# PSUM tile rotation in the branch gates, engine choice for the gated split, side-work cost estimate, and interleaving of the layer-boundary norm steps with the first projection unit

A Trainium2 kernel in Tile, reviewed for correctness before it was run.

## The reference

~~~python
import math
import numpy as np
import jax
import jax.numpy as jnp
from jax import lax
D_MODEL = 1024
BATCH = 1
SEQ = 1024
DEPTH = 2
GRID_W = 64
CTX_LEN = 256
HEAD_DIM = 64
D_CONV = 512
CONV_K = 31
NA_HEADS = 8
NA_MAX_ROWS = 8
NA_COLS = 16
WA_HEADS = 8
WA_KV_HEADS = 2
WA_WINDOW = 128
WA_BLOCK = 128
ROPE_BASE = 10000.0
EPS = 1e-6
D_NA = NA_HEADS * HEAD_DIM
D_WA = WA_HEADS * HEAD_DIM
D_WA_KV = WA_KV_HEADS * HEAD_DIM
SPLIT_SIZES = (2 * D_CONV, D_CONV, D_NA, D_NA, D_NA, D_NA, D_WA, D_WA_KV, D_WA_KV, D_WA, 3 * D_MODEL)
D_IN = sum(SPLIT_SIZES)
SPLIT_POINTS = tuple(int(v) for v in np.cumsum(SPLIT_SIZES)[:-1])
SPLIT_STARTS = (0,) + SPLIT_POINTS
kernel_name = 'hybrid_conv_natten_swa_prefix_dit_block'
def rms_norm(x, g):
    xf = x.astype(jnp.float32)
    y = xf * lax.rsqrt(jnp.mean(xf * xf, axis=-1, keepdims=True) + EPS)
    return (y * g.astype(jnp.float32)).astype(x.dtype)
def layer_norm(x, g, b):
    xf = x.astype(jnp.float32)
    mu = jnp.mean(xf, axis=-1, keepdims=True)
    var = jnp.mean(jnp.square(xf - mu), axis=-1, keepdims=True)
    y = (xf - mu) * lax.rsqrt(var + EPS)
    return (y * g.astype(jnp.float32) + b.astype(jnp.float32)).astype(x.dtype)
def depthwise_conv(x, w, b):
    y = lax.conv_general_dilated(
        x, w[:, None, :].astype(x.dtype), window_strides=(1,),
        padding=[(CONV_K // 2, CONV_K // 2)],
        dimension_numbers=('NWC', 'WIO', 'NWC'),
        feature_group_count=x.shape[-1])
    return y + b
def conv_branch(u_glu, u_gate, conv_w, conv_b, ln_g, ln_b, w_proj):
    a = u_glu[..., :D_CONV] * jax.nn.sigmoid(u_glu[..., D_CONV:])
    a = depthwise_conv(a, conv_w, conv_b)
    a = jax.nn.silu(layer_norm(a, ln_g, ln_b))
    return (a * jax.nn.silu(u_gate)) @ w_proj
def split_heads(t, n):
    return t.reshape(t.shape[0], t.shape[1], n, HEAD_DIM)
def rotate(x, pos):
    half = x.shape[-1] // 2
    inv = ROPE_BASE ** (-jnp.arange(half, dtype=jnp.float32) / half)
    ang = pos.astype(jnp.float32)[:, None] * inv[None, :]
    cos = jnp.cos(ang)[None, :, None, :]
    sin = jnp.sin(ang)[None, :, None, :]
    x1 = x[..., :half].astype(jnp.float32)
    x2 = x[..., half:].astype(jnp.float32)
    return jnp.concatenate([x1 * cos - x2 * sin, x1 * sin + x2 * cos], axis=-1).astype(x.dtype)
def axial_rope(t, row_pos, col_pos):
    half = HEAD_DIM // 2
    return jnp.concatenate([rotate(t[..., :half], row_pos), rotate(t[..., half:], col_pos)], axis=-1)
def sink_softmax(s, sink):
    m = jnp.maximum(jnp.max(s, axis=-1, keepdims=True), sink)
    e = jnp.exp(s - m)
    return e / (jnp.sum(e, axis=-1, keepdims=True) + jnp.exp(sink - m))
def context_attention(q, k, v, sink):
    s = jnp.einsum('bqkgd,bnkd->bkgqn', q, k).astype(jnp.float32) * HEAD_DIM ** -0.5
    if sink is None:
        p = jax.nn.softmax(s, axis=-1)
    else:
        p = sink_softmax(s, sink.astype(jnp.float32)[None, :, :, None, None])
    o = jnp.einsum('bkgqn,bnkd->bqkgd', p.astype(v.dtype), v)
    return o.reshape(o.shape[0], o.shape[1], -1)
def neighbourhood_attention(q, k, v, k_ctx, v_ctx, rpb):
    B, S = q.shape[0], q.shape[1]
    rows = S // GRID_W
    kr = min(NA_MAX_ROWS, rows)
    scale = HEAD_DIM ** -0.5
    grid = (B, rows, GRID_W, NA_HEADS, HEAD_DIM)
    qg, kg, vg = q.reshape(grid), k.reshape(grid), v.reshape(grid)
    col_start = np.clip(np.arange(GRID_W) - NA_COLS // 2, 0, GRID_W - NA_COLS)
    col_idx = col_start[:, None] + np.arange(NA_COLS)[None, :]
    col_off = col_idx - np.arange(GRID_W)[:, None] + (NA_COLS - 1)
    rpb_cols = rpb[:, :, col_off]
    def row_fn(i):
        rs = jnp.clip(i - kr // 2, 0, rows - kr)
        q_i = lax.dynamic_index_in_dim(qg, i, axis=1, keepdims=False)
        k_w = lax.dynamic_slice_in_dim(kg, rs, kr, axis=1)[:, :, col_idx]
        v_w = lax.dynamic_slice_in_dim(vg, rs, kr, axis=1)[:, :, col_idx]
        row_off = rs + jnp.arange(kr) - i + (NA_MAX_ROWS - 1)
        bias = jnp.transpose(rpb_cols[:, row_off], (0, 2, 1, 3)).astype(jnp.float32)
        s_w = jnp.einsum('bjhd,brjchd->bhjrc', q_i, k_w).astype(jnp.float32) * scale + bias[None]
        s_c = jnp.einsum('bjhd,bnhd->bhjn', q_i, k_ctx).astype(jnp.float32) * scale
        s = jnp.concatenate([s_w.reshape(B, NA_HEADS, GRID_W, kr * NA_COLS), s_c], axis=-1)
        p = jax.nn.softmax(s, axis=-1).astype(v.dtype)
        p_w = p[..., :kr * NA_COLS].reshape(B, NA_HEADS, GRID_W, kr, NA_COLS)
        o = (jnp.einsum('bhjrc,brjchd->bjhd', p_w, v_w)
             + jnp.einsum('bhjn,bnhd->bjhd', p[..., kr * NA_COLS:], v_ctx))
        return o
    out = lax.map(row_fn, jnp.arange(rows))
    return jnp.moveaxis(out, 0, 1).reshape(B, S, NA_HEADS * HEAD_DIM)
def window_attention(q, k, v, k_ctx, v_ctx, sink):
    B, S = q.shape[0], q.shape[1]
    G = WA_HEADS // WA_KV_HEADS
    nb = S // WA_BLOCK
    span = WA_BLOCK + 2 * WA_WINDOW
    scale = HEAD_DIM ** -0.5
    qb = q.reshape(B, nb, WA_BLOCK, WA_KV_HEADS, G, HEAD_DIM)
    pad = ((0, 0), (WA_WINDOW, WA_WINDOW), (0, 0), (0, 0))
    kp = jnp.pad(k, pad)
    vp = jnp.pad(v, pad)
    rel = (jnp.arange(span) - WA_WINDOW)[None, :] - jnp.arange(WA_BLOCK)[:, None]
    in_window = jnp.abs(rel) <= WA_WINDOW
    sink_b = sink.astype(jnp.float32).reshape(1, WA_KV_HEADS, G, 1, 1)
    def block_fn(n):
        start = n * WA_BLOCK
        q_n = lax.dynamic_index_in_dim(qb, n, axis=1, keepdims=False)
        k_n = lax.dynamic_slice_in_dim(kp, start, span, axis=1)
        v_n = lax.dynamic_slice_in_dim(vp, start, span, axis=1)
        kpos = start - WA_WINDOW + jnp.arange(span)
        valid = in_window & ((kpos >= 0) & (kpos < S))[None, :]
        s_w = jnp.einsum('bqkgd,bskd->bkgqs', q_n, k_n).astype(jnp.float32) * scale
        s_w = jnp.where(valid, s_w, -jnp.inf)
        s_c = jnp.einsum('bqkgd,bnkd->bkgqn', q_n, k_ctx).astype(jnp.float32) * scale
        p = sink_softmax(jnp.concatenate([s_w, s_c], axis=-1), sink_b).astype(v.dtype)
        o = (jnp.einsum('bkgqs,bskd->bqkgd', p[..., :span], v_n)
             + jnp.einsum('bkgqn,bnkd->bqkgd', p[..., span:], v_ctx))
        return o
    out = lax.map(block_fn, jnp.arange(nb))
    return jnp.moveaxis(out, 0, 1).reshape(B, S, WA_HEADS * HEAD_DIM)
def merge_branches(a_glu, a_gate, o_na, n_gate, o_wa, w_gate, merge,
                   conv_w, conv_b, cln_g, cln_b, w_proj_a, w_proj_b, w_proj_c, w_o):
    y_a = conv_branch(a_glu, a_gate, conv_w, conv_b, cln_g, cln_b, w_proj_a)
    y_b = (o_na * jax.nn.silu(n_gate)) @ w_proj_b
    y_c = (o_wa * jax.nn.silu(w_gate)) @ w_proj_c
    g_a, g_b, g_c = jnp.split(merge, 3, axis=-1)
    y = jax.nn.sigmoid(g_a) * y_a + jax.nn.sigmoid(g_b) * y_b + jax.nn.sigmoid(g_c) * y_c
    return y @ w_o
def context_kv(hc, w_in_l):
    st = SPLIT_STARTS
    nk, nv = jnp.split(hc @ w_in_l[:, st[3]:st[5]], 2, axis=-1)
    wk, wv = jnp.split(hc @ w_in_l[:, st[7]:st[9]], 2, axis=-1)
    return nk, nv, wk, wv
def setup_inputs(seed: int = 0) -> dict:
    key = jax.random.key(seed)
    ks = jax.random.split(key, 24)
    L = DEPTH
    def nrm(k, shape, s):
        return jax.random.normal(k, shape, jnp.float32) * s
    return {
        'x': nrm(ks[0], (BATCH, SEQ, D_MODEL), 1.0),
        'c': nrm(ks[1], (BATCH, D_MODEL), 1.0),
        'ctx': nrm(ks[2], (BATCH, CTX_LEN, D_MODEL), 1.0),
        'c_ctx': nrm(ks[3], (D_MODEL,), 1.0),
        'norm_g': 1.0 + nrm(ks[4], (L, D_MODEL), 0.02),
        'w_ada': nrm(ks[5], (L, D_MODEL, 3 * D_MODEL), 0.5 * D_MODEL ** -0.5),
        'b_ada': nrm(ks[6], (L, 3 * D_MODEL), 0.02),
        'w_in': nrm(ks[7], (L, D_MODEL, D_IN), D_MODEL ** -0.5),
        'conv_w': nrm(ks[8], (L, CONV_K, D_CONV), CONV_K ** -0.5),
        'conv_b': nrm(ks[9], (L, D_CONV), 0.02),
        'cln_g': 1.0 + nrm(ks[10], (L, D_CONV), 0.02),
        'cln_b': nrm(ks[11], (L, D_CONV), 0.02),
        'w_proj_a': nrm(ks[12], (L, D_CONV, D_MODEL), D_CONV ** -0.5),
        'na_q_norm': 1.0 + nrm(ks[13], (L, HEAD_DIM), 0.02),
        'na_k_norm': 1.0 + nrm(ks[14], (L, HEAD_DIM), 0.02),
        'na_rpb': nrm(ks[15], (L, NA_HEADS, 2 * NA_MAX_ROWS - 1, 2 * NA_COLS - 1), 0.1),
        'w_proj_b': nrm(ks[16], (L, D_NA, D_MODEL), D_NA ** -0.5),
        'wa_q_norm': 1.0 + nrm(ks[17], (L, HEAD_DIM), 0.02),
        'wa_k_norm': 1.0 + nrm(ks[18], (L, HEAD_DIM), 0.02),
        'wa_sink': nrm(ks[19], (L, WA_HEADS), 1.0),
        'w_proj_c': nrm(ks[20], (L, D_WA, D_MODEL), D_WA ** -0.5),
        'w_o': nrm(ks[21], (L, D_MODEL, D_MODEL), D_MODEL ** -0.5),
    }
def reference(x, c, ctx, c_ctx, norm_g, w_ada, b_ada, w_in, conv_w, conv_b, cln_g, cln_b,
              w_proj_a, na_q_norm, na_k_norm, na_rpb, w_proj_b, wa_q_norm, wa_k_norm,
              wa_sink, w_proj_c, w_o):
    B, S, _ = x.shape
    N = ctx.shape[1]
    G = WA_HEADS // WA_KV_HEADS
    t = jnp.arange(S)
    row_pos = t // GRID_W
    col_pos = t % GRID_W
    for l in range(DEPTH):
        update_ctx = l < DEPTH - 1
        mod = jax.nn.silu(c) @ w_ada[l] + b_ada[l]
        mod_c = jax.nn.silu(c_ctx) @ w_ada[l] + b_ada[l]
        shift, scale, gate = jnp.split(mod[:, None, :], 3, axis=-1)
        shift_c, scale_c, gate_c = jnp.split(mod_c[None, None, :], 3, axis=-1)
        h = rms_norm(x, norm_g[l]) * (1.0 + scale) + shift
        hc = rms_norm(ctx, norm_g[l]) * (1.0 + scale_c) + shift_c
        (a_glu, a_gate, nq, nk, nv, n_gate, wq, wk, wv, w_gate, merge) = jnp.split(
            h @ w_in[l], SPLIT_POINTS, axis=-1)
        if update_ctx:
            cp = jnp.split(hc @ w_in[l], SPLIT_POINTS, axis=-1)
            nck, ncv, wck, wcv = cp[3], cp[4], cp[7], cp[8]
        else:
            nck, ncv, wck, wcv = context_kv(hc, w_in[l])
        nk_c = rms_norm(split_heads(nck, NA_HEADS), na_k_norm[l])
        nv_c = split_heads(ncv, NA_HEADS)
        wk_c = rms_norm(split_heads(wck, WA_KV_HEADS), wa_k_norm[l])
        wv_c = split_heads(wcv, WA_KV_HEADS)
        o_na = neighbourhood_attention(
            rms_norm(split_heads(nq, NA_HEADS), na_q_norm[l]),
            rms_norm(split_heads(nk, NA_HEADS), na_k_norm[l]),
            split_heads(nv, NA_HEADS), nk_c, nv_c, na_rpb[l])
        o_wa = window_attention(
            axial_rope(rms_norm(split_heads(wq, WA_HEADS), wa_q_norm[l]), row_pos, col_pos),
            axial_rope(rms_norm(split_heads(wk, WA_KV_HEADS), wa_k_norm[l]), row_pos, col_pos),
            split_heads(wv, WA_KV_HEADS), wk_c, wv_c, wa_sink[l])
        y = merge_branches(a_glu, a_gate, o_na, n_gate, o_wa, w_gate, merge,
                           conv_w[l], conv_b[l], cln_g[l], cln_b[l],
                           w_proj_a[l], w_proj_b[l], w_proj_c[l], w_o[l])
        x_new = x + gate * y
        if update_ctx:
            (ac_glu, ac_gate, ncq, _, _, nc_gate, wcq, _, _, wc_gate, merge_c) = cp
            q_na_c = rms_norm(split_heads(ncq, NA_HEADS), na_q_norm[l])[:, :, :, None, :]
            oc_na = context_attention(q_na_c, nk_c, nv_c, None)
            q_wa_c = rms_norm(split_heads(wcq, WA_HEADS), wa_q_norm[l]).reshape(
                B, N, WA_KV_HEADS, G, HEAD_DIM)
            oc_wa = context_attention(q_wa_c, wk_c, wv_c, wa_sink[l].reshape(WA_KV_HEADS, G))
            yc = merge_branches(ac_glu, ac_gate, oc_na, nc_gate, oc_wa, wc_gate, merge_c,
                                conv_w[l], conv_b[l], cln_g[l], cln_b[l],
                                w_proj_a[l], w_proj_b[l], w_proj_c[l], w_o[l])
            ctx = ctx + gate_c * yc
        x = x_new
    return x
_drawn_inputs = setup_inputs
def setup_inputs(seed=0):
    import zlib
    import numpy as np
    out = dict(_drawn_inputs(seed))
    spreads = {}
    factors = {'ctx': 4.247,
     'norm_g': 8.0,
     'b_ada': 5.991,
     'conv_b': 8.0,
     'cln_g': 8.0,
     'cln_b': 8.0,
     'na_q_norm': 8.0,
     'na_k_norm': 8.0,
     'na_rpb': 8.0,
     'wa_q_norm': 8.0,
     'wa_k_norm': 8.0,
     'wa_sink': 8.0}
    for name, (base, spread) in spreads.items():
        noise = np.random.default_rng([zlib.crc32(name.encode()), seed]).standard_normal(out[name].shape)
        drawn = base * np.exp(spread * noise) if base else spread * noise
        out[name] = jnp.asarray(drawn.astype(out[name].dtype))
    for name, factor in factors.items():
        out[name] = (out[name] * factor).astype(out[name].dtype)
    return out
~~~

## The kernel before

This version passed the check below.

Parts that the change does not touch are left out, as marked.

~~~python
from contextlib import ExitStack
import numpy as np
import concourse.bass as bass
import concourse.tile as tile
from concourse import mybir
from concourse._compat import with_exitstack
F32 = mybir.dt.float32
F32R = mybir.dt.float32r
I32 = mybir.dt.int32
AF = mybir.ActivationFunctionType
ALU = mybir.AluOpType
AX = mybir.AxisListType
PSUM = bass.MemoryType.PSUM
DRAM = bass.MemoryType.DRAM
L = 2
D = 1024
S = 1024
NC = 256
T = S + NC
EPS = 1e-6
NEG = -3.0e38
FILL_NS = (1975.0, 2300.0)
FIRST_NS = 8000.0
SHARE = (0.8, 0.6)
LOAD_AT = 0
SWITCH_NS = 0.0
BUILD_AT = ((0, 1), (0, 1))
ORDER = ("u1", "u2", "u3", "u4", "g0", "u5", "g1", "g2", "g3")
WF = 4
RF = 2
WU = 8
RU = 5
CVA = 2
END_NS = 4000.0
TL = 2
SOLO = 4
KC = 8
UW = 384
UC = 320
TAPS = 31
CPAD = 15
VP = 8
GROUPS = ((0, 512), (512, 512), (1024, 256))
# ... lines 44 to 53 left out
):
# ... lines 55 to 57 left out
    const = ctx.enter_context(tc.tile_pool(name="const", bufs=1))
    hpool = ctx.enter_context(tc.tile_pool(name="hpool", bufs=1))
    ps_mm = ctx.enter_context(tc.tile_pool(name="ps_mm", bufs=2, space=PSUM))
    ps_s = ctx.enter_context(tc.tile_pool(name="ps_s", bufs=1, space=PSUM))
    ps_t = ctx.enter_context(tc.tile_pool(name="ps_t", bufs=1, space=PSUM))
    ps_pv = ctx.enter_context(tc.tile_pool(name="ps_pv", bufs=1, space=PSUM))
    ps_tr = ctx.enter_context(tc.tile_pool(name="ps_tr", bufs=1, space=PSUM))
    dram = ctx.enter_context(tc.tile_pool(name="dram", bufs=1, space=DRAM))
    c_t = const.tile([128, KC, 2], F32, name="c_t")
    nc.sync.dma_start(out=c_t, in_=cc)
    ident = const.tile([128, 128], F32, name="ident")
    nc.sync.dma_start(out=ident, in_=ident_in)
    ones = const.tile([128, 128], F32, name="ones")
    nc.vector.memset(ones, 1.0)
    sc_t = const.tile([128, KC, 2], F32, name="sc_t")
# ... lines 73 to 75 left out
    small = ctx.enter_context(tc.tile_pool(name="small", bufs=1))
    sp = ctx.enter_context(tc.tile_pool(name="sp", bufs=1))
    x1_d = dram.tile([KC, 128, T], F32, name="x1_d")
    glu_d = dram.tile([4, 128, T], F32, name="glu_d")
    cv_d = dram.tile([4, 128, T], F32, name="cv_d")
    mg_d = {br: dram.tile([KC, 128, T], F32, name=f"mg_{br}_d") for br in "abc"}
    act_d = {br: dram.tile([4, 128, T], F32, name=f"act_{br}_d") for br in "abc"}
    v_d = [[dram.tile([T, 256 if u < 4 else 128], F32, name=f"v_d{l}{u}") for u in range(6)] for l in range(L)]
    qk_d = [[dram.tile([T, 256 if u < 4 else UC], F32, name=f"qk_d{l}{u}") for u in range(6)] for l in range(L)]
# ... lines 85 to 87 left out
    def rsqrt(pool, v, y, tag, bufs):
        shape = list(v.shape)
        a = pool.tile(shape, F32, tag=tag, bufs=bufs, name="rs_a")
        nc.vector.tensor_scalar(a.bitcast(I32), v.bitcast(I32), 1, None, ALU.logical_shift_right)
        nc.vector.tensor_scalar(y.bitcast(I32), a.bitcast(I32), -1, 0x5F3759DF - (1 << 31), ALU.mult, ALU.add)
        for _ in range(3):
            nc.vector.scalar_tensor_tensor(a, y, 0.5, v, ALU.mult, ALU.mult)
            nc.vector.tensor_tensor(a, a, y, ALU.mult)
            nc.vector.scalar_tensor_tensor(y, a, 1.5, y, ALU.subtract, ALU.mult)
    mods = []
    for l in range(L):
        m = const.tile([128, 24, 2], F32, name=f"mod{l}")
        mods.append(m)
    def load_layer_consts(l):
        t = {}
        def ld(nm, src, shape):
            t[nm] = const.tile(shape, F32, tag="lc_" + nm, bufs=2, name=f"lc_{nm}{l}")
# ... lines 105 to 118 left out
        t["kg"] = const.tile([128, 1], F32, tag="lc_kg", bufs=2, name=f"kg{l}")
# ... lines 120 to 122 left out
    def ada_load(l, j0, pool):
        src = w_ada[l].rearrange("(k p) n -> p k n", p=128)
        ws = []
        for k in range(0, KC, 2):
            w = pool.tile([128, 2, 512], F32, tag="ada", bufs=5, name="w_ada_t")
# ... lines 128 to 130 left out
    def ada_row(ws, ps, pool):
# ... lines 132 to 135 left out
        row = pool.tile([2, 512], F32, tag="ada_r", bufs=2, name="ada_row")
        nc.vector.tensor_copy(row, ps[0:2, :])
        return row
    def ada_turn(l, lc, j0, row):
        pt = ps_tr.tile([128, 512], F32, tag="tr", name="ada_pt")
# ... lines 141 to 146 left out
    def ada_blocks(items, pool):
        late = []
        def sums():
            while late:
                l, lc, j0, ncol, av = late.pop(0)
                pt = ps_tr.tile([128, 512], F32, tag="tr", name="ada_sum")
                for j in range(2):
                    for c in range(ncol):
                        nc.tensor.matmul(
                            pt[:, 2 * j + c:2 * j + c + 1], lhsT=av[:, c, j * 128:(j + 1) * 128], rhs=ones[:, 0:1],
                            start=True, stop=True
                        )
                nc.vector.tensor_tensor(
                    mods[l][:, j0:j0 + 2, 0:ncol], pt[:, 0:4].rearrange("p (j c) -> p j c", c=2)[:, :, 0:ncol],
                    lc["b_ada"][:, j0:j0 + 2, None].to_broadcast([128, 2, ncol]), ALU.add,
                )
        for l, lc, j0 in items:
            src = w_ada[l].rearrange("(k p) n -> p k n", p=128)
            ncol = 1 if l == L - 1 and j0 >= 16 else 2
            acc = pool.tile([128, 512], F32, tag="acc0", bufs=2, name="ada_acc")
            av = acc.rearrange("p (c n) -> p c n", c=2)
            for k0 in range(0, KC, 2):
                w = pool.tile([128, 512], F32, tag="acc1", bufs=2, name="w_ada_s")
                wv = w.rearrange("p (k n) -> p k n", k=2)
                nc.sync.dma_start(out=wv, in_=src[:, k0:k0 + 2, j0 * 128:j0 * 128 + 256])
                for k in range(k0, k0 + 2):
                    for c in range(ncol):
                        s = sc_t[:, k, c:c + 1]
                        if k == 0:
                            nc.vector.tensor_scalar(av[:, c], wv[:, 0], s, None, ALU.mult)
                        else:
                            nc.vector.scalar_tensor_tensor(
                                av[:, c], wv[:, k - k0], s, av[:, c], ALU.mult, ALU.add
                            )
                yield 2 * ncol * 490.0
                if k0 == 4:
                    sums()
            late.append((l, lc, j0, ncol, av))
        yield 6000.0
        sums()
    def gain_cols(l, lc, g, k0, nk):
        nc.vector.scalar_tensor_tensor(
            g[:, k0:k0 + nk], mods[l][:, 8 + k0:8 + k0 + nk, :], 1.0,
            lc["norm_g"][:, k0:k0 + nk, None].to_broadcast([128, nk, 2]), ALU.add, ALU.mult
        )
    def split_tiles(gi):
        n = GROUPS[gi][1]
        hh = hpool.tile([128, KC, n], F32R, tag=f"hh{gi}", name=f"hh{gi}")
        hl = hpool.tile([128, KC, n], F32R, tag=f"hl{gi}", name=f"hl{gi}")
        return hh, hl
    class Norm:
        def __init__(self, gi, pool, bufs=2):
            self.gi, self.pool, self.n = gi, pool, GROUPS[gi][1]
            self.acc = pool.tile([128, 512], F32, tag=("acc0", "acc1")[gi % 2], bufs=bufs, name="sqa")[:, 0:self.n]
        def add(self, x, k):
            if k == 0:
                nc.scalar.activation(self.acc, x, AF.Square)
                return
            sq = self.pool.tile([128, 512], F32, tag="t", bufs=3, name="sq")
            nc.scalar.activation(sq[:, 0:self.n], x, AF.Square)
            nc.vector.tensor_tensor(self.acc, self.acc, sq[:, 0:self.n], ALU.add)
        def steps(self, l, xt, g):
            n, gi, pool = self.n, self.gi, self.pool
            nb = n // 128
            ps = ps_tr.tile([128, 512], F32, tag="tr", name="ss_ps")
# ... lines 212 to 215 left out
            v = small.tile([128, 4], F32, tag="nv", bufs=2, name="n_var")[:, 0:nb]
            r = small.tile([128, 4], F32, tag="nr", bufs=2, name="n_rstd")[:, 0:nb]
            nc.vector.tensor_scalar(v, ps[:, 0:nb], 1.0 / D, EPS, ALU.mult, ALU.add)
            rsqrt(small, v, r, "na", 2)
            dg = pool.tile([128, 512], F32, tag="t", bufs=3, name="diag")
            for j in range(nb):
                nc.gpsimd.tensor_scalar(dg[:, j * 128:(j + 1) * 128], ident, r[:, j:j + 1], 1.0, ALU.mult, ALU.mult)
            yield
            ps = ps_tr.tile([128, 512], F32, tag="tr", name="sr_ps")
# ... lines 225 to 230 left out
            for k in range(KC):
# ... lines 232 to 234 left out
                nc.vector.scalar_tensor_tensor(
                    hl[:, k, :], xt[:, k, :], shift, f32(hh[:, k, :]), ALU.add, ALU.subtract
                )
                yield
    def unit_weights(src, pa):
        return [unit_chunk(src, k, pa) for k in range(KC)]
    def unit_chunk(src, k, pa, pool=None):
        n = src.shape[2]
        raw = pa.tile([128, UW], F32, tag="ru", bufs=RU, name="ru")
        nc.sync.dma_start(out=raw[:, 0:n], in_=src[:, k, :])
        if pool is None:
            w = pa.tile([128, 2, UW], F32R, tag="wu", bufs=WU, name="wu")
        else:
            w = pool.tile([128, 2, UW], F32R, tag="wv", bufs=2, name="wu_b")
        nc.scalar.activation(w[:, 0, 0:n], raw[:, 0:n], AF.Copy)
        nc.vector.tensor_tensor(w[:, 1, 0:n], raw[:, 0:n], f32(w[:, 0, 0:n]), ALU.subtract)
        return w
    def wa_rope(v, t, pool, tab):
        nh = v.shape[1]
        r1 = pool.tile([128, 160], F32, tag="r1", bufs=1, name="r1")
        r2 = pool.tile([128, 160], F32, tag="r2", bufs=1, name="r2")
# ... lines 256 to 259 left out
        for e in range(2):
            cs, sn = tab[:, 8 if e else t, 0, :], tab[:, 8 if e else t, 1, :]
            nc.gpsimd.tensor_tensor(a1, vv[:, :, e], cs[:, None, None, :].to_broadcast(bc), ALU.mult)
            nc.gpsimd.tensor_tensor(a2, vv[:, :, e], sn[:, None, None, :].to_broadcast(bc), ALU.mult)
            nc.gpsimd.tensor_tensor(vv[:, :, e, 0], a1[:, :, 0], a2[:, :, 1], ALU.subtract)
            nc.gpsimd.tensor_tensor(vv[:, :, e, 1], a1[:, :, 1], a2[:, :, 0], ALU.add)
    class Unit:
        def __init__(self, l, u, pa, st):
# ... lines 268 to 270 left out
            self.ss = sp.tile([128, 10, 5], F32, tag="ss", bufs=2, name="ss")
            self.rstd = sp.tile([128, 10, 5], F32, tag="rstd", bufs=3, name="rstd")
# ... lines 273 to 291 left out
        def out(self, t, ps):
# ... lines 293 to 297 left out
            sq = pa.tile([128, UC], F32, tag="sq", bufs=1, name="usq")
# ... lines 299 to 302 left out
            stg = pa.tile([128, UC], F32, tag="stg", bufs=2, name="stg")
# ... lines 304 to 313 left out
            vt = pa.tile([128, 2, 2, 64], F32R, tag="vr", bufs=2, name="vr")
            nv = 2 if na else 1
            pv = ps[:, nqk:UW].rearrange("p (a d) -> p a d", d=64)
            nc.scalar.activation(vt[:, 0:nv, 0, :], pv, AF.Copy)
            nc.vector.tensor_tensor(vt[:, 0:nv, 1, :], pv, f32(vt[:, 0:nv, 0, :]), ALU.subtract)
            self.late.append((
                v_d[l][u][t * 128:(t + 1) * 128, :], f32(vt[:, 0:nv]).rearrange("p a b d -> p (a b d)")
            ))
        def close(self):
            self.send()
            nh = self.nh
            var = sp.tile([128, 10, 5], F32, tag="var", bufs=1, name="var")
# ... lines 326 to 328 left out
    def project_unit(l, u, h, pa, st, ws=None, unit=None, begin=0):
# ... lines 330 to 333 left out
        for t in range(begin, 10):
            ps = mm_tile("u_ps")
            for k in range(KC):
                ns = unit.chunk(t, k, ws[k], h, ps)
# ... lines 338 to 342 left out
    def transposed(src, gi, na):
        t0, nt = ((0, 4), (4, 4), (8, 2))[gi]
        ps = ps_tr.tile([128, 512], F32, tag="tr", name="t_ps")
# ... lines 346 to 351 left out
    GT = ((0, 4), (4, 8), (8, 10))
# ... lines 353 to 359 left out
    def build_head(l, st, u, pb, half, na, kload=None, qload=None, scale=None):
# ... lines 361 to 364 left out
        if kload:
            nm = pb.tile([128, 10, 128], F32, tag="nm", bufs=1, name="nrm")
            for o in (0, 64):
                nc.sync.dma_start(out=nm[:, :, o:o + 64], in_=src[:, :, kload[0]:kload[0] + 64])
            kh = pb.tile([128, T], F32R, tag="kh", bufs=2, name="kh")
            kl = pb.tile([128, T], F32R, tag="kl", bufs=2, name="kl")
            def norm_k(gi):
                a, b = GT[gi]
                nc.gpsimd.tensor_tensor(
                    nm[:, a:b, :], nm[:, a:b, :], rstd[:, a:b, kload[1]:kload[1] + 1].to_broadcast([128, b - a, 128]),
                    ALU.mult
                )
            def turn_k(gi):
# ... lines 378 to 381 left out
                nc.scalar.activation(hi, ps, func, scale=scale)
                nc.vector.scalar_tensor_tensor(lo, ps, scale, f32(hi), ALU.mult, ALU.subtract)
            st["k"] = (kh, kl)
            parts += [(norm_k, turn_k, gi) for gi in range(3)]
        if qload:
            st["nmq"] = pb.tile([128, 10, 128], F32, tag="nmq", bufs=1, name="nrmq")
            nc.sync.dma_start(out=st["nmq"][:, 0:nqt, :], in_=src[:, 0:nqt, qload[0]:qload[0] + 128])
        nmq = st["nmq"]
        qt = pb.tile([128, T], F32R, tag="qst", bufs=2, name="qst")
        st["q"] = qt
        def norm_q(gi):
            if qload:
                a, b = GT[gi]
                v = nmq[:, a:b, :].rearrange("p t (h d) -> p t h d", d=64)
                nc.gpsimd.tensor_tensor(
                    v, v, rstd[:, a:b, qload[1]:qload[1] + 2, None].to_broadcast([128, b - a, 2, 64]), ALU.mult
                )
        def turn_q(gi):
            o, n = GROUPS[gi]
            ps, hi, lo = ordered(na, gi, transposed(nmq, gi, na)[64 * half:64 * half + 64, 0:n], qt[0:64], qt[64:128])
            nc.scalar.activation(hi, ps, AF.Copy)
            nc.vector.tensor_tensor(lo, ps, f32(hi), ALU.subtract)
        parts += [(norm_q, turn_q, gi) for gi in range(3 if l == 0 else 2)]
        yield
# ... lines 406 to 411 left out
    def na_build(l, head, st, lc, pb, hs):
        u, hd = head // 2, head % 2
        vc = pb.tile([128, 2, 128], F32R, tag="vc", bufs=2, name="vc")
# ... lines 415 to 420 left out
    def na_tiles(l, head, lc, pb, hs, bias_t, mask_t):
# ... lines 422 to 426 left out
        for n2 in range(5 if l == 0 else 4):
# ... lines 428 to 432 left out
            for i in range(2):
                n = 2 * n2 + i
                if n < 8:
                    b0, b1 = max(n - 1, 0), min(n + 2, 8)
                    w = (b1 - b0) * 128
                    for b in range(b0, b1):
                        if b not in vl:
                            vl[b] = pb.tile([128, 128], F32R, tag="vp", bufs=VP, name="vp")
# ... lines 441 to 453 left out
    def wa_tiles(l, head, st, lc, pb, hs, mask_t):
        kk, qt = hs["kk"], hs["qt"]
        src = v_d[l][4 + head // 4].rearrange("(t p) c -> p t c", p=128)
        if head % 4 == 0:
            vc = pb.tile([128, 2, 128], F32R, tag="vc", bufs=2, name="wvc")
# ... lines 459 to 463 left out
        for n2 in range(5 if l == 0 else 4):
            pair = [None, dst[:, n2 * 256:(n2 + 1) * 256].rearrange("p (g x) -> p g x", g=2), False]
            for i in range(2):
                n = 2 * n2 + i
                if n < 8:
                    b0, b1 = max(n - 1, 0), min(n + 2, 8)
                    w = (b1 - b0) * 128
                    for b in range(b0, b1):
                        if b not in wv:
                            wv[b] = pb.tile([128, 128], F32R, tag="vp", bufs=VP, name="wv")
# ... lines 474 to 484 left out
    class Tile:
# ... lines 486 to 490 left out
        def scores(self):
            w, pb, k0 = self.w, self.pb, self.b0 * 128
            q = self.qt[:, self.q0:self.q0 + 128]
            sp = ps_s.tile([128, 1024], F32, tag="s", name="sp")
# ... lines 495 to 503 left out
            self.p = pb.tile([128, 641], F32, tag="p", bufs=TL + 1, name="p")
            if self.sink is not None:
                nc.vector.tensor_copy(self.p[:, n:n + 1], self.sink)
            m = pb.tile([128, 1], F32, tag="nmx", bufs=4, name="nmx")
# ... lines 508 to 516 left out
            self.den = pb.tile([128, 1], F32, tag="den", bufs=4, name="den")
# ... lines 518 to 520 left out
        def weights(self):
            rd = self.pb.tile([128, 1], F32, tag="rd", bufs=4, name="rd")
            nc.vector.reciprocal(rd, self.den)
            p = self.p[:, 0:self.nch * 128]
            nc.gpsimd.tensor_scalar(p, p, rd, 1.0, ALU.mult, ALU.mult)
        def turn(self):
            nch = self.nch
            tp = ps_t.tile([128, 1024], F32, tag="t", name="tp")
            for c in range(nch):
                nc.tensor.transpose(tp[:, c * 128:(c + 1) * 128], self.p[:, c * 128:(c + 1) * 128], ident)
            self.pt = self.pb.tile([128, 5, 2, 128], F32R, tag="pt", bufs=2, name="pt")
            tv = tp[:, 0:nch * 128].rearrange("p (c q) -> p c q", q=128)
            nc.scalar.activation(self.pt[:, 0:nch, 0, :], tv, AF.Copy)
            nc.vector.tensor_tensor(self.pt[:, 0:nch, 1, :], tv, f32(self.pt[:, 0:nch, 0, :]), ALU.subtract)
        def values(self):
            if self.idx == 0:
# ... lines 537 to 545 left out
    def combine(pv, dst, na, pb):
        a = pb.tile([128, 2, 128], F32, tag="cb_a", bufs=1, name="cb_a")
        nc.scalar.activation(a, pv[:, :, 1, :], AF.Copy)
        b = pb.tile([128, 2, 128], F32, tag="cb_b", bufs=1, name="cb_b")
        nc.vector.tensor_tensor(b, pv[:, :, 0, :], a, ALU.add)
        e = pb.tile([128, 2, 128], F32, tag="cb_a", bufs=1, name="cb_e")
        nc.scalar.activation(e[0:64], b[64:128], AF.Copy)
        ob = pb.tile([128, 2, 128], F32, tag="ob", bufs=2, name="ob")
        o, b, e = ob[0:64], b[0:64], e[0:64]
        if na:
            o = o.rearrange("p g (i x) -> p i g x", i=2)
            b, e = [v.rearrange("p i (g x) -> p i g x", g=2) for v in (b, e)]
        nc.gpsimd.tensor_tensor(o, b, e, ALU.add)
        flush()
        unsent.append((dst, ob[0:64]))
# ... lines 561 to 565 left out
    def new_pv():
        t = ps_pv.tile([128, 512], F32, tag="pv", name="pv")
        return t.rearrange("p (a b c) -> p a b c", a=2, b=2)
    def load_w(src, pw, eng=nc.gpsimd):
        n = src.shape[1]
        raw = pw.tile([128, 4, 128], F32, tag="rf", bufs=RF, name="rf")
        nc.sync.dma_start(out=raw[:, 0:n, :], in_=src)
        w = pw.tile([128, 2, 4, 128], F32R, tag="wf", bufs=WF, name="wf")
        nc.scalar.activation(w[:, 0, 0:n, :], raw[:, 0:n, :], AF.Copy)
        eng.tensor_tensor(w[:, 1, 0:n, :], raw[:, 0:n, :], f32(w[:, 0, 0:n, :]), ALU.subtract)
        return w
    def load_block(src, pw, eng=(nc.gpsimd, nc.gpsimd)):
        return chunks_of([load_w(src[:, 4 * i:4 * i + 4, :], pw, eng[i]) for i in range(2)])
    def run(gen):
        for _ in gen:
            pass
    class Fill:
# ... lines 583 to 588 left out
        def pull(self, ns):
            self.debt += ns
            while self.debt > 0 and self.items:
                self.step()
            if not self.items:
                self.debt = 0.0
        def step(self):
            try:
                self.debt -= next(self.items[0][1])
            except StopIteration:
                self.done.add(self.items.pop(0)[0])
        def finish(self, name):
            while any(n == name for n, _ in self.items):
                self.step()
            self.debt = 0.0
    def product(w, kn, hx, n, ps):
        hh, hl = hx
        for k in range(kn):
            for i, (b, a) in enumerate(((0, hh), (0, hl), (1, hh))):
                nc.tensor.matmul(
                    ps[:, 0:n], lhsT=w(k, b), rhs=a[:, k, 0:n],
                    start=(k == 0 and i == 0), stop=(k == kn - 1 and i == 2),
                )
            if k < kn - 1:
                yield 3 * max(n / 2.4, 107)
    def chunks_of(ws):
        return lambda k, b: ws[k // 4][:, b, k % 4, :]
    def mm_tile(name):
        return ps_mm.tile([128, 512], F32, tag="mm", name=name)
    flip = [0]
    def s_tile(name):
        flip[0] ^= 1
        if flip[0]:
            return ps_s.tile([128, 1024], F32, tag="s", name=name)
        return ps_t.tile([128, 1024], F32, tag="t", name=name)
    def glu(l, c, h, pa, ngr):
        ws = unit_weights(wG[l, c], pa)
        yield SWITCH_NS
        for gi in range(ngr):
            o, n = GROUPS[gi]
            pg = mm_tile("glu_g")
            yield from product(lambda k, b: ws[k][:, b, 0:128], KC, h[gi], n, pg)
            yield 3 * max(n / 2.4, 107)
            pvv = mm_tile("glu_v")
            yield from product(lambda k, b: ws[k][:, b, 128:256], KC, h[gi], n, pvv)
            for i in range(0, n, 256):
                t = pa.tile([128, UC], F32, tag="stg", bufs=2, name="glu_t")[:, 0:256]
                nc.scalar.activation(t, pg[:, i:i + 256], AF.Tanh, scale=0.5)
                nc.vector.scalar_tensor_tensor(t, t, 1.0, pvv[:, i:i + 256], ALU.add, ALU.mult)
                nc.sync.dma_start(out=glu_d[c][:, o + i:o + i + 256], in_=t)
            yield 3 * max(n / 2.4, 107)
    def conv(l, lo, hi, c, lc, pc):
        n = hi - lo
        cost = n / 0.96 + 220
        a = pc.tile([128, S + 2 * CPAD], F32, tag="cva", bufs=CVA, name="cv_in")
# ... lines 644 to 647 left out
        r = pc.tile([128, S], F32, tag="cvr", bufs=2, name="cv_out")[:, 0:n]
# ... lines 649 to 652 left out
        for k in range(1, TAPS):
# ... lines 654 to 656 left out
            elif odd is None:
                odd = pc.tile([128, S], F32, tag="cvo", bufs=1, name="cv_odd")[:, 0:n]
# ... lines 659 to 665 left out
    def conv_norm(l, gi, lc, pc):
        o, n = GROUPS[gi]
        nb = n // 128
        step = n / 0.96 + 160
        xs = []
        for c in range(4):
            a = pc.tile([128, 512], F32, tag=f"ln_x{gi}{c}", bufs=1, name="ln_in")
            nc.sync.dma_start(out=a[:, 0:n], in_=cv_d[c][:, o:o + n])
            xs.append(a[:, 0:n])
        acc = pc.tile([128, 512], F32, tag=f"ln_s{gi}", bufs=1, name="ln_s")[:, 0:n]
        yield 0.0
        nc.vector.tensor_tensor(acc, xs[0], xs[1], ALU.add)
        for c in (2, 3):
            nc.vector.tensor_tensor(acc, acc, xs[c], ALU.add)
        yield 3 * step
        ps = ps_tr.tile([128, 512], F32, tag="tr", name="ln_ps")
        nc.tensor.matmul(ps[:, 0:n], lhsT=ones, rhs=acc, start=True, stop=True)
        for c in range(4):
            nc.vector.scalar_tensor_tensor(xs[c], ps[:, 0:n], -1.0 / 512, xs[c], ALU.mult, ALU.add)
            sq = acc if c == 0 else ps_pv.tile([128, 512], F32, tag="pv", name="ln_sq")[:, 0:n]
            nc.scalar.activation(sq, xs[c], AF.Square)
            if c > 0:
                nc.vector.tensor_tensor(acc, acc, sq, ALU.add)
        yield 7 * step
        ps = ps_tr.tile([128, 512], F32, tag="tr", name="ln_ps2")
        for j in range(nb):
# ... lines 692 to 694 left out
        v = small.tile([128, 4], F32, tag="nv", bufs=2, name="n_var")[:, 0:nb]
        r = small.tile([128, 4], F32, tag="nr", bufs=2, name="n_rstd")[:, 0:nb]
        nc.vector.tensor_scalar(v, ps[:, 0:nb], 0.25 / 512, EPS, ALU.mult, ALU.add)
        rsqrt(small, v, r, "na", 2)
        for j in range(nb):
            nc.gpsimd.tensor_scalar(acc[:, j * 128:(j + 1) * 128], ident, r[:, j:j + 1], 1.0, ALU.mult, ALU.mult)
        yield 2500.0
        ps = ps_tr.tile([128, 512], F32, tag="tr", name="ln_pr")[:, 0:n]
        nc.tensor.matmul(ps, lhsT=ones, rhs=acc, start=True, stop=True)
        for c in range(4):
            nc.vector.tensor_tensor(xs[c], xs[c], ps, ALU.mult)
            nc.scalar.activation(
                xs[c], xs[c], AF.Identity, scale=lc["cln_g"][:, c:c + 1], bias=lc["cln_b"][:, c:c + 1]
            )
        yield 4 * step
        for c in range(4):
            nc.scalar.activation(acc, xs[c], AF.Tanh)
            nc.vector.scalar_tensor_tensor(xs[c], acc, 1.0, xs[c], ALU.add, ALU.mult)
            nc.sync.dma_start(out=act_d["a"][c][:, o:o + n], in_=xs[c])
        yield 4 * step
    def in_turns(gens):
        gens = list(gens)
        while gens:
            for g in list(gens):
                cost = next(g, None)
                if cost is None:
                    gens.remove(g)
                else:
                    yield cost
    def gate(w, h, gi, t):
        n = GROUPS[gi][1]
        ps = mm_tile("gt_ps")
        yield from product(w, KC, h[gi], n, ps)
        nc.scalar.activation(t, ps[:, 0:n], AF.Tanh, scale=0.5)
        nc.vector.scalar_tensor_tensor(t, t, 1.0, ps[:, 0:n], ALU.add, ALU.mult)
        yield 3 * max(n / 2.4, 107)
    def gated(br, c, gi, t, ov, og):
        o, n = GROUPS[gi]
        a0, a1 = t, ov[:, 0:n]
        if br == "b" and gi < 2:
            a0 = a0.rearrange("p (r b c) -> p r b c", r=8, b=8)
            a1 = a1.rearrange("p (b r c) -> p r b c", b=8, r=8)
        nc.gpsimd.tensor_tensor(a0, a0, a1, ALU.mult)
        nc.scalar.activation(og[gi][0][:, c, :], t, AF.Copy)
        nc.gpsimd.tensor_tensor(og[gi][1][:, c, :], t, f32(og[gi][0][:, c, :]), ALU.subtract)
    def gated_tiles(po, ngr):
        og = []
        for gi in range(ngr):
            n = GROUPS[gi][1]
            og.append((
                po.tile([128, 4, n], F32R, tag=f"ogh{gi}", name=f"ogh{gi}"),
                po.tile([128, 4, n], F32R, tag=f"ogl{gi}", name=f"ogl{gi}"),
            ))
        return og
    I0 = {"a": 0, "b": 4, "c": 8}
    J0 = {"a": 12, "b": 20, "c": 28}
    class Pace:
        def __init__(self, gen, share):
            self.gen, self.share, self.credit = gen, share, 0.0
        def pull(self, ns):
            self.credit += ns * self.share
            while self.credit > 0:
                cost = next(self.gen, None)
                if cost is None:
                    self.credit = -1e12
                else:
                    self.credit -= cost
# ... lines 762 to 766 left out
    def merge_gates(l, h, pw, ngr, merges):
        flip = 0
        while merges.ready:
            br, f, w = merges.ready.pop(0)
            for gi in range(ngr):
                o, n = GROUPS[gi]
                flip ^= 1
                ps = s_tile("mg_ps") if merges.wide and flip else mm_tile("mg_ps")
                yield from product(w, KC, h[gi], n, ps)
                t = pw.tile([128, 512], F32, tag="t", bufs=3, name="mg_t")
# ... lines 777 to 780 left out
    class Merges:
# ... lines 782 to 784 left out
        def load(self, l, pw):
            if self.todo:
                br, f = self.todo.pop(0)
                eng = nc.vector if self.wide else nc.gpsimd
                self.ready.append((br, f, load_block(wF[l, J0[br] + f], pw, (eng, eng))))
    def gate_blocks(l, br, h, pw, px, og, ngr, side):
        ws = [load_block(wF[l, I0[br]], pw)]
        for c in range(4):
# ... lines 793 to 795 left out
            for gi in range(ngr):
                o, n = GROUPS[gi]
                ov = px.tile([128, 544], F32, tag="cv", bufs=1, name="ov")
                nc.sync.dma_start(out=ov[:, 0:n], in_=act_d[br][c][:, o:o + n])
                t = pw.tile([128, 512], F32, tag="t", bufs=3, name="gt_t")[:, 0:n]
                along(gate(w, h, gi, t), side)
                gated(br, c, gi, t, ov, og)
    def project(l, br, pw, og, y, first, ngr, side, then=None):
        pi = "abc".index(br)
        wps = [chunks_of([load_w(wP[l, pi, f], pw)]) for f in range(2)]
        flip = 0
        for f in range(KC):
            wp = wps.pop(0)
            if f + 2 < KC:
                wps.append(chunks_of([load_w(wP[l, pi, f + 2], pw)]))
            for gi in range(ngr):
                o, n = GROUPS[gi]
                t = pw.tile([128, 512], F32, tag="t", bufs=3, name="mg_in")
                nc.sync.dma_start(out=t[:, 0:n], in_=mg_d[br][f][:, o:o + n])
                flip ^= 1
                pp = s_tile("pp_ps") if flip else mm_tile("pp_ps")
                along(product(wp, 4, og[gi], n, pp), side)
                side.pull(3 * max(n / 2.4, 107))
                if first:
                    nc.vector.scalar_tensor_tensor(y[gi][:, f, :], t[:, 0:n], 1.0, pp[:, 0:n], ALU.add, ALU.mult)
                else:
                    nc.vector.scalar_tensor_tensor(t[:, 0:n], t[:, 0:n], 1.0, pp[:, 0:n], ALU.add, ALU.mult)
                    eng = nc.vector if then else nc.gpsimd
                    eng.tensor_tensor(y[gi][:, f, :], y[gi][:, f, :], t[:, 0:n], ALU.add)
            if then:
                then(f)
    def output_pass(l, gis, y, ysp, pw, xsrc, norms=None, side=iter(())):
        dst = out if l == L - 1 else x1_d
        def load(f):
            xr = {}
            for gi in gis:
                o, n = GROUPS[gi]
                xr[gi] = pw.tile([128, 512], F32, tag="t", bufs=3, name="xr")
# ... lines 834 to 836 left out
        for f in range(KC):
            w, xr = nxt
            for gi in gis:
                o, n = GROUPS[gi]
                ci = 1 if gi == 2 else 0
                ps = s_tile("wo_ps") if (f * len(gis) + gi) % 2 else mm_tile("wo_ps")
                run(product(w, KC, ysp[gi], n, ps))
                if gi == gis[0] and f + 1 < KC:
# ... lines 845 to 847 left out
                )
                nc.gpsimd.dma_start(out=dst[f][:, o:o + n], in_=y[gi][:, f, :])
                if norms:
                    norms[gi].add(y[gi][:, f, :], f)
            next(side, None)
            next(side, None)
    def sched():
        return tc.manual_schedule(engines={mybir.EngineType.PE})
    def attention(l, st, lc, pb, fill):
        need = {0: 0, 2: 1, 4: 2, 6: 3, 8: 4, 12: 5}
        info = [{} for _ in range(16)]
        mask_t = pb.tile([128, 896], F32, name="mask_t")
        nc.sync.dma_start(out=mask_t, in_=wa_mask)
        bias_t = [pb.tile([128, 640], F32, name=f"bias{i}") for i in range(2)]
        for bt in bias_t:
            nc.gpsimd.memset(bt[:, 384:640], 0.0)
        def build(i):
            if i in need:
# ... lines 866 to 869 left out
        first = build(0)
        next(first)
        fill.pull(FIRST_NS)
        for _ in first:
            fill.pull(1500.0)
        last = []
        for i in range(16):
            nxt = None
            tiles = na_tiles(l, i, lc, pb, info[i], bias_t, mask_t) if i < 8 else wa_tiles(l, i - 8, st, lc, pb, info[i], mask_t)
            for n, tile_ in enumerate(tiles):
# ... lines 880 to 887 left out
                if nxt is not None and (n == LOAD_AT or n > BUILD_AT[l][i % 2]):
                    next(nxt, None)
                fill.pull(f * 0.5)
                if len(last) > TL:
# ... lines 892 to 899 left out
        flush()
    def advance(gen, tiles):
        for _ in range(KC * tiles):
            next(gen)
    ctx.enter_context(sched())
    h = {}
    state = {}
    def wa_tables(l, pb):
        state["rope"] = pb.tile([128, 9, 2, 16], F32, name="rope_t")
        nc.sync.dma_start(out=state["rope"], in_=rope)
        state["gain"] = pb.tile([128, 5, 64], F32, name="wa_gain_t")
        nc.sync.dma_start(out=state["gain"], in_=wa_gain[l])
    def side_pool(l, nm, left):
        return tc.tile_pool(name=f"{nm}{l}", bufs=1, reuse_waits="tile", side="left" if left == (l == 0) else "right")
    lcg = load_layer_consts(0)
    lc = next(lcg)
    spa = ExitStack()
    pa = spa.enter_context(side_pool(0, "pa", True))
    with side_pool(0, "st", False) as st:
        xs = {gi: st.tile([128, KC, GROUPS[gi][1]], F32, name=f"x{gi}") for gi in range(3)}
# ... lines 920 to 924 left out
        g = const.tile([128, KC, 2], F32, tag="gcol", name="gcol0")
# ... lines 926 to 928 left out
        for k in range(KC):
            norm.add(xs[0][:, k, :], k)
        step = norm.steps(0, xs[0], g)
        next(step)
        row = ada_row(wa[0], mm_tile("ada_ps"), st)
        wa[8] = ada_load(0, 8, st)
        next(step)
        ada_turn(0, lc, 0, row)
        row = ada_row(wa[8], mm_tile("ada_ps"), st)
        units = [Unit(0, u, pa, state) for u in range(2)]
        ws0, ws1 = [], {}
# ... lines 940 to 946 left out
        gain_cols(0, lc, g, 0, 4)
        m = [mm_tile("u_ps") for _ in range(2)]
        two = [ps_s.tile([128, 1024], F32, tag="s", name="u_ps"), ps_t.tile([128, 1024], F32, tag="t", name="u_ps")]
        pvb = ps_pv.tile([128, 512], F32, tag="pv", name="u_ps")
# ... lines 951 to 953 left out
        def by_chunk(k):
            next(step)
            for u, t, ps in begun:
                units[u].chunk(t, k, (ws0, ws1)[u][k], h, ps)
# ... lines 958 to 962 left out
        row = ada_row(wa[4], ps_tr.tile([128, 512], F32, tag="tr", name="ada_ps"), st)
# ... lines 964 to 968 left out
        row = ada_row(wa[12], ps_tr.tile([128, 512], F32, tag="tr", name="ada_ps"), st)
# ... lines 970 to 980 left out
        for k in range(KC):
            norm.add(xs[1][:, k, :], k)
        step1 = norm.steps(0, xs[1], g)
        next(step1)
        by_chunk(6)
        next(step1)
        by_chunk(7)
        run(step1)
        unit0 = project_unit(0, 0, h, pa, state, ws0, units[0], 4)
        advance(unit0, 2)
        norm = Norm(2, st, 1)
        for k in range(KC):
            norm.add(xs[2][:, k, :], k)
        step = norm.steps(0, xs[2], g)
        next(step)
        advance(unit0, 1)
        run(step)
        run(unit0)
    for l in range(L):
        ngr = 3 if l == 0 else 2
# ... lines 1001 to 1034 left out
        with side_pool(l, "pc", True) as pools["pc"]:
            norming = Pace(side_norm(), SHARE[0])
            along(pools["mg"], norming)
            if l + 1 < L:
                lcg = load_layer_consts(l + 1)
                lc_next = next(lcg)
                run(lcg)
            og = gated_tiles(po, ngr)
            gate_blocks(l, "b", h, pw, pools["pc"], og, ngr, norming)
            norming.finish()
        px = sw.enter_context(side_pool(l, "px", True))
        py = sw.enter_context(side_pool(l, "py", True))
        y = {gi: py.tile([128, KC, GROUPS[gi][1]], F32, name=f"y{gi}") for gi in range(ngr)}
# ... lines 1048 to 1051 left out
        for br in "bca":
            if br != "b":
                og = gated_tiles(po, ngr)
                gate_blocks(l, br, h, pw, px, og, ngr, side)
            if br == "a":
                break
            project(l, br, pw, og, y, br == "b", ngr, side)
        ysp = {gi: split_tiles(gi) for gi in range(ngr)}
        def split_y(f):
            for gi in range(ngr):
                nc.scalar.activation(ysp[gi][0][:, f, :], y[gi][:, f, :], AF.Copy, scale=0.25)
                nc.vector.scalar_tensor_tensor(
                    ysp[gi][1][:, f, :], y[gi][:, f, :], 0.25, f32(ysp[gi][0][:, f, :]), ALU.mult, ALU.subtract
                )
        project(l, "a", pw, og, y, False, ngr, side, lambda f: f and split_y(f - 1))
        side.finish()
        split_y(KC - 1)
# ... lines 1069 to 1071 left out
            output_pass(l, (0, 1), y, ysp, pw, xsrc)
            sw.close()
            return
        spa = ExitStack()
        pa = spa.enter_context(side_pool(l + 1, "pa", True))
        lc = lc_next
        g = const.tile([128, KC, 2], F32, tag="gcol", name=f"gcol{l + 1}")
        gain_cols(l + 1, lc, g, 0, KC)
        norms = {gi: Norm(gi, px) for gi in range(3)}
        output_pass(l, (0,), y, ysp, pw, xsrc, norms)
        h = {}
        def first_norm():
            yield
            yield from norms[0].steps(l + 1, y[0], g)
        step = first_norm()
        output_pass(l, (1, 2), y, ysp, pw, xsrc, norms, step)
        run(step)
        ws0 = unit_weights(wU[l + 1, 0], pa)
        unit0 = project_unit(l + 1, 0, h, pa, state, ws0)
        steps = [norms[gi].steps(l + 1, y[gi], g) for gi in (1, 2)]
        advance(unit0, 1)
        next(steps[0])
        next(steps[1])
        advance(unit0, 1)
        for step in steps:
            run(step)
        run(unit0)
        sw.close()
_ORDER = [
    "xT", "cc", "w_ada", "b_ada", "norm_g", "wU", "wG", "wF", "wP", "wO", "conv_w", "conv_b", "cln_g", "cln_b",
    "na_gain", "wa_gain", "na_bias", "wa_sink", "wa_mask", "rope", "ident_in",
]
def _layout(inp):
    f = np.float32
    a = {k: np.asarray(v) for k, v in inp.items()}
    r = {}
    xt = np.concatenate([a["x"][0], a["ctx"][0]], axis=0).T
    r["xT"] = xt.reshape(KC, 128, T)
    r["cc"] = np.stack([a["c"][0].reshape(KC, 128).T, a["c_ctx"].reshape(KC, 128).T], axis=-1)
    r["w_ada"] = a["w_ada"]
    cols = lambda v, n: v.reshape(L, n, 128).transpose(0, 2, 1)
    r["b_ada"] = cols(a["b_ada"], 24)
    r["norm_g"] = cols(a["norm_g"], KC)
    w = a["w_in"]
    us = []
    for u in range(4):
        us.append(np.concatenate([w[:, :, b + u * 128:b + (u + 1) * 128] for b in (1536, 2048, 2560)], axis=-1))
    for g in range(2):
# ... lines 1120 to 1163 left out
def kernel(**inputs):
# ... lines 1165 to 1168 left out
    args = [
        nc.dram_tensor("in_" + n, arrays[n].shape, mybir.dt.from_np(arrays[n].dtype), kind="ExternalInput").ap()
        for n in _ORDER
    ]
    args.append(nc.dram_tensor("out_y", (KC, 128, S), F32, kind="ExternalOutput").ap())
# ... lines 1174 to 1179 left out
~~~

## The change

The edit aims to cut stalls on the tensor engine. Gate products alternate between the "mm" tiles and the wide "s"/"t" tiles, so a gate need not wait for an earlier one's evacuation. For the last chunk of a gated branch, the low-part subtraction moves from GpSimd to the Vector engine. At the layer boundary, the norm steps of groups 1 and 2 are woven chunk by chunk between matmul chunks of the next layer's first unit, and the modulation side work reports one flat cost per step.

~~~diff
--- before.py
+++ after.py
@@ -177,9 +177,9 @@
                         else:
                             nc.vector.scalar_tensor_tensor(
                                 av[:, c], wv[:, k - k0], s, av[:, c], ALU.mult, ALU.add
                             )
-                yield 2 * ncol * 490.0
+                yield 4 * 490.0
                 if k0 == 4:
                     sums()
             late.append((l, lc, j0, ncol, av))
         yield 6000.0
@@ -614,9 +614,9 @@
     def chunks_of(ws):
         return lambda k, b: ws[k // 4][:, b, k % 4, :]
     def mm_tile(name):
         return ps_mm.tile([128, 512], F32, tag="mm", name=name)
-    flip = [0]
+    flip, turns = [0], [0]
     def s_tile(name):
         flip[0] ^= 1
         if flip[0]:
             return ps_s.tile([128, 1024], F32, tag="s", name=name)
@@ -722,9 +722,10 @@
                 else:
                     yield cost
     def gate(w, h, gi, t):
         n = GROUPS[gi][1]
-        ps = mm_tile("gt_ps")
+        turns[0] ^= 1
+        ps = s_tile("gt_ps") if turns[0] else mm_tile("gt_ps")
         yield from product(w, KC, h[gi], n, ps)
         nc.scalar.activation(t, ps[:, 0:n], AF.Tanh, scale=0.5)
         nc.vector.scalar_tensor_tensor(t, t, 1.0, ps[:, 0:n], ALU.add, ALU.mult)
         yield 3 * max(n / 2.4, 107)
@@ -735,9 +736,10 @@
             a0 = a0.rearrange("p (r b c) -> p r b c", r=8, b=8)
             a1 = a1.rearrange("p (b r c) -> p r b c", b=8, r=8)
         nc.gpsimd.tensor_tensor(a0, a0, a1, ALU.mult)
         nc.scalar.activation(og[gi][0][:, c, :], t, AF.Copy)
-        nc.gpsimd.tensor_tensor(og[gi][1][:, c, :], t, f32(og[gi][0][:, c, :]), ALU.subtract)
+        eng = nc.vector if c == 3 else nc.gpsimd
+        eng.tensor_tensor(og[gi][1][:, c, :], t, f32(og[gi][0][:, c, :]), ALU.subtract)
     def gated_tiles(po, ngr):
         og = []
         for gi in range(ngr):
             n = GROUPS[gi][1]
@@ -1090,11 +1092,16 @@
         unit0 = project_unit(l + 1, 0, h, pa, state, ws0)
         steps = [norms[gi].steps(l + 1, y[gi], g) for gi in (1, 2)]
         advance(unit0, 1)
         next(steps[0])
+        advance(unit0, 1)
+        next(steps[0])
         next(steps[1])
-        advance(unit0, 1)
         for step in steps:
+            for i in range(2 * KC):
+                next(unit0)
+                if i % 2 == 0:
+                    next(step)
             run(step)
         run(unit0)
         sw.close()
 _ORDER = [
~~~

## The check

The check is the build for the chip, then a run in the instruction-level simulator with its race detector on. The run must end, and the outputs must be finite and agree with the reference within bounds. The ways it can end:

A. it passes
B. a data race: two accesses to the same memory (SBUF, PSUM or DRAM) that nothing orders, a PSUM bank conflict among them
C. a semaphore race: a wait that different increments can meet, or an increment or clear that is not ordered with a wait and can change what the wait sees
D. deadlock or hang: instructions wait on each other for ever, whether the build finds the cycle, the simulator stops, or the run times out
E. NaN or inf turns up in an output or on the way
F. wrong values: finite, but they differ from the reference by more than the check allows
G. a read of memory that was never written or still holds another tile's data, or an access out of bounds
H. the build refuses the kernel: no space, an operand or instruction that the hardware rules do not allow, or a check of the builder such as low-precision accumulation
I. the chip stops the program with an error

## The review, before the run

**Generator counts at the layer boundary.** A bare `next` on an exhausted generator would abort the build.
- `steps` shows one `yield` before `sr_ps` and one per `k`.
- At the start of layer 0, `step` gets two `next` calls and then one per `by_chunk(k)` for k = 0..7. That already-working path needs at least ten yields. Two must precede the k loop, because the second `next` comes before `gain_cols` writes `g`.
- `steps[0]` now gets 2 + 8 = 10 `next` calls and `steps[1]` gets 1 + 8 = 9. `run(step)` drains the rest.
- `unit0` gets 8 + 8 + 16 + 16 = 48 of its 80 yields.

**Order of h against its readers.** The two `advance` calls cover tiles 0 and 1. The first woven loop covers tiles 2 and 3. All four read group 0, which the earlier `run(step)` finished. `run(steps[0])` ends before tile 4, so tiles 4 and 5 in the second loop read a complete `h[1]`. Tiles 8 and 9 run after `run(steps[1])`. No chunk reads an unwritten half.

**The single "tr" slot, the place of least trust.** The new order on the tensor engine, whose order is manual, is `ss_ps` of group 1, tile 1, `sr_ps` of group 1, `ss_ps` of group 2, tile 2.
- With `bufs=1`, the second `ss_ps` cannot be written until every reader of `sr_ps` is done.
- Layer 0 calls `ada_turn`, which takes "tr", after the second `next(step)` and before `g` exists. That indicates the readers finish before the second yield.
- Even if they sat in the k loop, they would need only `y[1]`, `g`, `mods` and the `hh1`/`hl1` slots. The last PE readers of those slots are in `output_pass(l, (1, 2), ...)`, which is earlier.
- No reader waits on a later matmul, so the worst case is a stall and not a cycle.
- `sr_ps` of group 2 waits only for the variance read of its `ss_ps`.

**Gate tiles in "s"/"t".**
- `gate` keeps its tile open while `along` pulls side work. A second request for the same slot from the side, mid-product, would deadlock the in-order PE.
- The side work that can be read uses other slots. `conv_norm` takes "tr" and "pv"; `ada_blocks` takes "tr" and consumes it in the same step.
- `project` already holds `s_tile` under the same `side`. Wide `merge_gates` can hold it under `norming`.
- Gate calls are sequential and evacuate before returning. Attention, which also uses "s" and "t", has ended by then.
- Each tile spans two banks, and `ps[:, 0:n]` with n ≤ 512 stays in the first. The Trainium skill's PSUM page limits one matmul output to one bank; this holds. The five pools still total 2 + 2 + 2 + 1 + 1 = 8 banks.
- The first matmul has `start=True`, so old bank contents are overwritten.

**Toggle state.** `turns` is a list and is mutated in place, so the closure works. A changed `flip` parity only swaps which wide tile comes next.

**Engine swap in `gated`.** The Vector engine reads two SBUF operands that both start at partition 0 and writes an F32R tile, as other low parts do. The fp32 subtraction is the same. Tile derives the ordering with the `AF.Copy` write of the high part and with the later matmul reads.

**`yield 4 * 490.0`.** For `ncol == 1` the reported cost rises from 980 to 1960, so side work advances more slowly. `side.finish()` still runs before `gain_cols(l + 1, ...)`. The accumulator slots (`bufs=2`) and the `late` list keep the same order.

**Other slots.** "nv", "nr" and "na" have two buffers and "t" in `px` has three. Each `dg` dies at its own `sr_ps` matmul. The woven loops use no "mm" tile besides those of the unit. No SBUF size changes.

Some helper lines are hidden, notably the setup of the second `side`. That leaves some deadlock risk.

Chances: A 92%, B 1%, C 0.5%, D 3.5%, E 0.5%, F 1%, G 0.5%, H 0.8%, I 0.2%.

Forecast: A.

## The result

The version passed the check. It also gave the right result on a Trainium2 chip.

## An earlier try

An earlier version of this change read memory that it had not written, or went out of bounds:

~~~text
RuntimeError: Attempt to read data for sbuf tensor hh2_16976 (id: 2499) accessed memory that's potentially conflicting with
  - hh2_15224 (line 194, id: 2298)
~~~

From that version to this one:

~~~diff
--- before.py
+++ after.py
@@ -1091,22 +1091,23 @@
         ws0 = unit_weights(wU[l + 1, 0], pa)
         unit0 = project_unit(l + 1, 0, h, pa, state, ws0)
         steps = [norms[gi].steps(l + 1, y[gi], g) for gi in (1, 2)]
         advance(unit0, 1)
         next(steps[0])
         advance(unit0, 1)
         next(steps[0])
         next(steps[1])
         for step in steps:
-            for _ in range(2 * KC):
+            for i in range(2 * KC):
                 next(unit0)
-                if _ % 2 == 0:
+                if i % 2 == 0:
                     next(step)
+            run(step)
         run(unit0)
         sw.close()
 _ORDER = [
     "xT", "cc", "w_ada", "b_ada", "norm_g", "wU", "wG", "wF", "wP", "wO", "conv_w", "conv_b", "cln_g", "cln_b",
     "na_gain", "wa_gain", "na_bias", "wa_sink", "wa_mask", "rope", "ident_in",
 ]
 def _layout(inp):
     f = np.float32
     a = {k: np.asarray(v) for k, v in inp.items()}
~~~

## Which parts matter

Each of these was run through the same check:

- the change without its part at lines 181 to 181 (from `yield 2 * ncol * 490.0`) of the kernel before: passed the check
- the change without its part at lines 726 to 726 (from `ps = mm_tile("gt_ps")`) of the kernel before: passed the check

## Why

**The woven norm steps decide the case.** Chunk `k` of a group's `hh`/`hl` tiles is written on one resume of `steps`, and `unit0` reads those chunks in its matmuls. Tiles 0 to 3 of the unit belong to group 0, tiles 4 to 7 to group 1, tiles 8 and 9 to group 2. `advance` spends `KC` resumes per tile. The two `advance` calls therefore cover tiles 0 and 1, the first woven loop tiles 2 and 3, the second tiles 4 and 5, and `run(unit0)` the rest.

`steps[0]` gets two resumes before the loops and eight inside its loop, ten in all. `steps[1]` gets one and eight, nine in all. The printed lines show one `yield` before `sr_ps` and one per `k`, so nine; some lines between are left out.

The earlier try fixes the number. It had the same resumes but no `run(step)`, and its refused read was of `hh2_16976`, while no error named `hh1`.
- With fewer than ten yields, the tenth bare `next` on `steps[0]` would have raised StopIteration.
- With more than ten, `hh1` would have lacked its last chunk, and tile 4 reads `hh1` before tile 8 reads `hh2`.

So `steps` has ten yields, and nine resumes stop after `k = 6`. Chunk 7 of `hh2` was never written, and those bytes still belonged to `hh2_15224`. In the printed lines the previous taker of that tag is `ysp`.

The added `run(step)` performs that tenth resume for `steps[1]` before `run(unit0)` reaches tile 8. For `steps[0]` nothing is left to write; the line only exhausts the generator. The small slip is thus the missing line, and it was run.

**The "tr" slot.** With `bufs=1`, code order is `ss_ps` of group 1, `sr_ps` of group 1, `ss_ps` of group 2. The waiter is the third, and the holder `sr_ps` stands before it. Layer 0 calls `ada_turn`, which takes "tr", after the second `next(step)` and before `gain_cols` writes `g`. Readers of `sr_ps` that needed `g` could not come later without closing a cycle there, and that path already passed. The earlier try had this "tr" order too and got as far as a simulated read of `hh2`.

**Gate tiles.** `gate` now alternates `s_tile` and `mm_tile`. Each tile is read by the Tanh and the `scalar_tensor_tensor` in the same call, before the next gate's matmuls in code. Of the generators printed, `conv_norm` takes "tr" and "pv" and `ada_blocks` takes "tr"; which of them run as side work stands on lines left out. A side generator that took "s" or "t" twice in mid-product could make the in-order PE wait on a gate tile that was still accumulating; not run. The version with `ps = mm_tile("gt_ps")` restored also passed, so correctness does not rest on the rotation.

**Flat cost.** `yield 4 * 490.0` differs from the old line only where `ncol` is 1, and changes only pacing. The version with the old line passed too. `side.finish()` drains the side work before `gain_cols(l + 1, ...)` reads `mods`.

**Engine swap.** `eng = nc.vector if c == 3 else nc.gpsimd` keeps the operands and the operation. Tile orders it after the `AF.Copy` that writes the high part and before the matmuls that read the low part.

**Not settled.** No run isolates the engine swap or the weave as a whole. The bodies of `side_norm` and of the second `side`, and the exact readers of `sr_ps`, stand on lines left out. No timing is shown.

## On a chip

The result states that this version also gave the right result on a Trainium2 chip. A simulator pass alone leaves open real engine timing: the Trainium skill's PSUM page says that two engines on one bank and quadrant at once raise an error on hardware, and here Tile's ordering of same-bank accesses is what prevents it. How many chip runs were made and how fast they were is not shown.

## The review in hindsight

The forecast was right, and the resume count decided it: "`steps[0]` now gets 2 + 8 = 10 `next` calls and `steps[1]` gets 1 + 8 = 9. `run(step)` drains the rest." The review also saw that the nine printed yields could not be all, and used the layer 0 path to put the number at ten or more.

It left the exact number open and did not need it, since it placed tiles 8 and 9 after `run(steps[1])`. With ten yields, "the rest" is nothing for `steps[0]` and one whole chunk of `hh2` and `hl2` for `steps[1]`. That makes `run(step)` the one line that keeps tiles 8 and 9 from reading stale bytes.

The review gave the least trust to the "tr" slot, and set deadlock at 3.5% against 0.5% for a read of unwritten memory. The earlier try broke in the second way, beside the place that was counted. The "tr" argument itself held, and so did the ones on the gate tiles, the cost estimate and the engine swap.

## What to carry to other kernels

When a producer generator is woven into a consumer by fixed numbers of `next` calls, count the resumes of each instance separately. Two instances in one loop may enter it with different head starts, and the one that is behind can leave its last chunk unwritten. Before each consumer step, resume its producer past every chunk that the step reads, or drain the producer explicitly. Where a slot is reused, a missing chunk need not be empty: it can still belong to the earlier tile, and here the simulator refused the read.
